# A change to a kernel

A Trainium2 kernel in raw Bass. Each change is traced through the code before it is run; then its result is given, and at the end why.

## The inputs

From the reference program:

~~~python
D_MODEL = 2048
BATCH = 1
SEQ = 256
DEPTH = 1
N_BRANCH = 4
BRANCH_WIDTH = D_MODEL // 4
LRU_WIDTH = BRANCH_WIDTH
LRU_BLOCKS = 8
LRU_BLOCK_DIM = LRU_WIDTH // LRU_BLOCKS
LRU_CONV = 4
LRU_C = 8.0
POOL_WIDTH = BRANCH_WIDTH
POOL_WINDOWS = (2, 4, 8, 16)
POOL_GROUPS = 4
POOL_GROUP_DIM = POOL_WIDTH // POOL_GROUPS
SCONV_WIDTH = BRANCH_WIDTH
SCONV_K = 3
ATTN_HEADS = 8
HEAD_DIM = BRANCH_WIDTH // ATTN_HEADS
ATTN_WIDTH = ATTN_HEADS * HEAD_DIM
Q_BLOCK = 128
D_FF = 4 * D_MODEL
EPS = 1e-6
IN_SIZES = (LRU_WIDTH, POOL_WIDTH, 3 * SCONV_WIDTH, 3 * ATTN_WIDTH, ATTN_HEADS, N_BRANCH * D_MODEL)
N_IN = sum(IN_SIZES)
HEAD_DIM_2 = 128
DIL_GROUPS = ((128, 1), (512, 4), (2048, 16))
HEADS_PER_DIL_GROUP = 4
N_HEADS_A = HEADS_PER_DIL_GROUP * len(DIL_GROUPS)
N_HEADS_B = 4
WIDTH_A = N_HEADS_A * HEAD_DIM_2
WIDTH_B = N_HEADS_B * HEAD_DIM_2
A_OUT = HEADS_PER_DIL_GROUP * HEAD_DIM_2
D_IN = 3 * WIDTH_A + 3 * WIDTH_B + 2 * D_MODEL
D_FF_2 = 5632
CONV_WIDTH = 3
def setup_inputs(seed=0):
    out = dict(first_inputs(seed))
    for name, value in second_inputs(seed + 1).items():
        if name != "x":
            out[name + "_2"] = value
    return out
def setup_inputs(seed=0):
    import zlib
    import numpy as np
    out = dict(_drawn_inputs(seed))
    spreads = {}
    factors = {'lru_br': 40.266, 'lru_bi': 28.859, 'q_norm_g': 4.137, 'k_norm_g': 4.253, 'conv_b_2': 8.0}
    for name, (base, spread) in spreads.items():
        noise = np.random.default_rng([zlib.crc32(name.encode()), seed]).standard_normal(out[name].shape)
        drawn = base * np.exp(spread * noise) if base else spread * noise
        out[name] = __import__('jax').numpy.asarray(drawn.astype(out[name].dtype))
    for name, factor in factors.items():
        out[name] = (out[name] * factor).astype(out[name].dtype)
    return out
~~~

## The kernel

This version passes the check below. Parts that the changes do not touch are left out, as marked.

~~~python
from contextlib import ExitStack
import numpy as np
import concourse.bass as bass
from concourse import mybir
F32 = mybir.dt.float32
F32R = mybir.dt.float32r
ACT = mybir.ActivationFunctionType
ALU = mybir.AluOpType
AX = mybir.AxisListType
P = 128
S = 256
D = 2048
KT = D // P
BW = 512
BT = BW // P
DFF = 8192
DFF2 = 5632
N_F = 4096
N_G = 4104
HEADS = 8
HD = 64
N_G2 = 6144
SLOTS = 4
GROUPS = 3
EPS = 1e-6
NEG = -1.0e30
RING = 4
TINY = 2.0 ** -116
HD2_SCALE = 128.0 ** -0.5
def param_columns():
    sizes = [("g_mix", 16), ("g_mlp", 16), ("g_mix_pre2", 16), ("g_mix_post2", 16), ("g_ffn_pre2", 16),
             ("g_ffn_post2", 16), ("lru_conv_w", 16), ("lru_conv_b", 4), ("lru_br", 4), ("lru_bi", 4),
             ("lru_lambda", 4), ("pool_scale", 4), ("sconv_w", 12), ("q_g", 1), ("k_g", 1), ("forget_b", 1),
             ("conv_w2", 3 * 88), ("conv_b2", 88)]
    at, cols = 0, {}
    for name, n in sizes:
        cols[name] = at
        at += n
    return cols, at
def slope(head):
    return float(np.float32(2.0) ** np.float32(-8.0 * (head + 1) / (SLOTS * GROUPS)))
# ... lines 42 to 66 left out
class Phase:
    def __init__(self, kind, units, U, ppu, name, quarter=0, group=0, half=0):
        self.kind, self.units, self.U, self.ppu, self.name = kind, units, U, ppu, name
        self.quarter, self.group, self.half = quarter, group, half
        self.piece0 = self.unit0 = self.bodies = 0
        self.count0 = {}
ADDS = {
# ... lines 74 to 85 left out
def plan():
    ph = [Phase("proj", 10, 2, 4, name="proj_a"), Phase("proj", 6, 2, 4, name="proj_b")]
# ... lines 88 to 110 left out
    piece = unit = 0
# ... lines 112 to 114 left out
        x.piece0, x.unit0, x.bodies = piece, unit, x.units // x.U
# ... lines 116 to 120 left out
    return ph
def unit_no(ph, i, j):
    return i * ph.U + (ph.unit0 + j)
def piece_no(ph, i, j, s):
    return i * (ph.U * ph.ppu) + (ph.piece0 + j * ph.ppu + s)
def after(name, ph, i, j):
    adds = ADDS[name][ph.kind][:ph.U]
    return i * sum(adds) + (ph.count0[name] + sum(adds[:j + 1]))
def tiles(buf, at, n=1):
    if isinstance(at, int):
        return buf[:, at:at + n, :]
    return buf[:, bass.ds(at, n), :]
def tile(buf, at):
    return tiles(buf, at).rearrange("p o n -> p (o n)")
def flat3(buf, t):
    return buf[:, t:t + 3, :].rearrange("p o n -> p (o n)").rearrange("p (e n) -> p e n", e=2)
def zview(buf, t):
    return buf[:, t:t + 2, :].rearrange("p o n -> p (o n)")[:, 0:3 * P]
def build(nc, A, out):
    PH = plan()
    BY = {x.name: x for x in PH}
    COL, NPAR = param_columns()
    with ExitStack() as ctx:
        def sb(name, shape, dt=F32):
            return ctx.enter_context(nc.sbuf_tensor(name, shape, dt))
        def sem(name):
            return ctx.enter_context(nc.semaphore(name))
# ... lines 148 to 150 left out
        act_a = sb("act_a", [P, KT, 2 * S], F32R)
        act_b = sb("act_b", [P, KT, 2 * S], F32R)
        G = sb("gates", [P, 32, S])
        PJ = sb("proj", [P, 34, S])
# ... lines 155 to 158 left out
        summ = sb("summ", [P, 2, 2, S])
# ... lines 160 to 164 left out
        ps = ctx.enter_context(nc.psum_tensor("ps_gemm", [P, 2, 2, 2 * S], F32))
        pm = ctx.enter_context(nc.psum_tensor("ps_small", [P, 4, 2 * S], F32))
# ... lines 167 to 180 left out
        resid = PJ[:, 0:KT, :]
        merged_m = PJ[:, KT:2 * KT, :]
        def pcol(name, i=0):
            c = COL[name]
            if isinstance(i, int):
                return par[:, c + i:c + i + 1]
            return par[:, bass.ds(i + c, 1)]
        MERGE_A = ["mix_a0", "gates_a1", "mix_a1", "gates_a2", "mix_a2", "gates_a3"]
        MERGE_B = ["mix_b0", "gates_b1"]
# ... lines 190 to 194 left out
        summed = sem("summed")
        epi_done = sem("epi_done")
        step = {k: sem(k) for k in ADDS}
        scaled, acted, conv_base = step["scaled"], step["acted"], step["conv_base"]
        conv_tap, conv_done = step["conv_tap"], step["conv_done"]
        merged, high_out, squared, sq_added = step["merged"], step["high_out"], step["squared"], step["sq_added"]
# ... lines 201 to 231 left out
        def rows(w):
            return w.rearrange("(t p) n -> p t n", p=P)
        W = {k: rows(A[k]) for k in ("w_in", "w_branch", "w_out", "w_mlp_up", "w_mlp_down", "w_in_2",
# ... lines 235 to 277 left out
        def slot(ph, j, s):
            return (j * ph.ppu + s) % RING
        def over(eng, body, start, end):
            if end - start > 1:
                with eng.Fori(start, end) as i:
                    body(i)
            elif end > start:
                body(start)
        def skewed(eng, pending, ph, pieces, epilogue, started=False, once=None):
            U, last = ph.U, ph.bodies - 1
            if not started:
                pieces(ph, 0, 0)
            if pending:
                pending()
            def body(i):
                for j in range(U):
                    if j + 1 < U:
                        pieces(ph, i, j + 1)
                    else:
                        pieces(ph, i + 1, 0)
                    if once and isinstance(i, int) and i == 0 and j == 0:
                        once()
                    epilogue(ph, i, j)
            if once:
                assert last > 0
                body(0)
            over(eng, body, 1 if once else 0, last)
            for j in range(U - 1):
                pieces(ph, last, j + 1)
                epilogue(ph, last, j)
            return lambda: epilogue(ph, last, U - 1)
        def fed(pending, phases, piece, epilogue, ended):
            for ph in phases:
                for i in range(ph.bodies):
                    for j in range(ph.U):
                        for s in range(ph.ppu):
                            piece(ph, i, j, s)
                            if s == ph.ppu - 1:
                                if pending:
                                    pending()
                                pending = (lambda ph=ph, i=i, j=j: epilogue(ph, i, j))
                            yield
            ended.append(pending)
        def take(stream, n=None):
            for _ in stream if n is None else range(n):
                if n is not None:
                    next(stream, None)
        def bank(ph, j):
            return (ph.unit0 + j) % 2
        def end_piece(ph, i, j):
            return piece_no(ph, i, j, ph.ppu - 1) + 1 + RING
        def dst_tile(ph, i, j):
            q, n, u = ph.quarter, ph.name, i * ph.U + j
            if n == "proj_b":
                return u * 2 + 20
            if n.startswith("slots0"):
                return u * 2 + (16 if n.endswith("end") else 0)
            if n.startswith("slots1"):
                return u * 2 + (16 if n.endswith("end") else 0) + 18
            if n.startswith("gates_b"):
                return u * 2 + 12
            if ph.kind == "gate":
                return i * 4 + 2 * j
            if ph.kind.startswith("branch4"):
                return i * 2 + 4 * q
            if ph.kind.startswith("branch2"):
                return i * 4 + (8 * ph.half + 2 * (j // 2))
            if ph.kind == "upconv":
                return i * 2
            return u * 2
        def proj_tiles(ph, t0):
            if ph.name.startswith("proj"):
                return tiles(PJ, t0, 2)
            if isinstance(t0, int) and t0 >= 32:
                return tiles(PJ, t0 - 32 + 16, 2)
            return tiles(G, t0, 2)
        def slot_tile(half, k):
            t = 18 * half + k
            return G[:, t, :] if t < 32 else PJ[:, t - 32 + 16, :]
        def group_bank(q, g):
            if q == 0:
                return pm[:, 2, g * P:g * P + P]
            return pm[:, g // 2, (g % 2) * S:(g % 2) * S + S]
        def by_query(t, q):
            flat = PJ[:, t:t + 5, :].rearrange("p o n -> p (o n)")
            if q == 0:
                return flat[:, 0:3 * P].rearrange("p (g n) -> p g n", g=GROUPS)
            return flat[:, 3 * P:9 * P].rearrange("p (g n) -> p g n", g=GROUPS)
        def probs(q):
            return by_query(25, q)
        def probs_t(q):
            return by_query(20, q)
        block = ctx.enter_context(nc.Block())
        @block.sync
        def _(sp):
            sp.sem_inc(split_done, RING)
            for b in range(4):
                sp.dma_start(tiles(G, 4 * b, 4), x_v[:, 4 * b:4 * b + 4, :]).then_inc(in_x[b], 16)
            sp.dma_start(par[:], A["params"]).then_inc(in_par, 16)
            sp.dma_start(common[:], A["common"]).then_inc(in_common, 16)
            for ph in PH:
                def body(i, ph=ph):
                    for j in range(ph.U):
                        for s in range(ph.ppu):
                            n, at = piece_no(ph, i, j, s), slot(ph, j, s)
                            src = source(ph, i, j, s)
                            kn = src.shape[1]
                            sp.wait_ge(split_done, n + 1)
                            sp.dma_start(raw[:, at, 0:kn * S].rearrange("p (t n) -> p t n", t=kn),
                                         src).then_inc(raw_full[at], 16)
                over(sp, body, 0, ph.bodies)
            fin = BY["ple_gate"]
            for u in range(8):
                sp.wait_ge(epi_done, fin.unit0 + u + 1 + 2)
                sp.dma_start(out_v[:, 2 * u:2 * u + 2, :], tiles(PJ, 2 * u, 2)).then_inc(stored, 16)
            sp.wait_ge(stored, 8 * 16)
        @block.tensor
        def _(pe):
            pe.sem_inc(w_used, RING)
            def high(t):
                return t[:, 0:S]
            def piece(ph, x_in, need, i, j, s):
                n, g, at = unit_no(ph, i, j), bank(ph, j), slot(ph, j, s)
                kn = 2 if ph.name == "ple" else 4
                if s == 0:
                    pe.wait_ge(summed, n + 1)
                if need:
                    need(i, j, s)
                pe.wait_ge(split_done, piece_no(ph, i, j, s) + 1 + RING)
                for k in range(kn):
                    x = x_in(i, j, 4 * s + k)
                    first = s == 0 and k == 0
                    final = s == ph.ppu - 1 and k == kn - 1
                    for t in range(2):
                        o = k * S + t * P
                        nc.tensor.matmul(ps[:, g, t, :], wh[:, at, o:o + P], x,
                                         start=first, stop=False, skip_group_check=True)
                        last = nc.tensor.matmul(ps[:, g, t, 0:S], wl[:, at, o:o + P], high(x),
                                                start=False, stop=final, skip_group_check=True)
                last.then_inc(w_used, 1)
            def units(ph, x_in, need=None, once=None):
                def body(i):
                    for j in range(ph.U):
                        for s in range(ph.ppu):
                            piece(ph, x_in, need, i, j, s)
                        if once and isinstance(i, int) and i == 0 and j == 0:
                            once()
                if once:
                    body(0)
                over(pe, body, 1 if once else 0, ph.bodies)
            def straight(phases):
                for ph, x_in, need in phases:
                    for i in range(ph.bodies):
                        for j in range(ph.U):
                            for s in range(ph.ppu):
                                piece(ph, x_in, need, i, j, s)
                                yield
            def from_buf(buf):
                return lambda i, j, k: buf[:, k, :]
            def ssq(n, ready, value):
                pe.wait_ge(ready, value)
                if n:
                    pe.wait_ge(rms_ready, n)
                nc.tensor.matmul(pm[:, 3, 0:S], ones, sqacc[:, 0, :], start=True, stop=False)
                nc.tensor.matmul(pm[:, 3, 0:S], ones, sqacc[:, 1, :], start=False, stop=True).then_inc(ssq_ready, 1)
            pe.wait_ge(in_common, 16)
            def need_x(i, j, s):
                pe.wait_ge(lo0, 2 * (s + 1))
# ... lines 446 to 531 left out
                def need_y(i, j, s):
                    pe.wait_ge(y_done, 16)
                units(BY[f"mix_a{q}"], lambda i, j, k: act_b[:, 4 * j + k, :], need_y)
            def after_phase(name, extra=None):
                src = BY[name]
                def need(i, j, s):
                    done = (src.unit0 + min(src.units, 2 * (s + 1))) if src.kind != "upconv" else (
                        src.unit0 + min(src.units, 4 * (s + 1)))
                    if extra:
                        extra(s)
                    pe.wait_ge(epi_done, done + 2)
                return need
            def need_m(i, j, s):
                if s < 3:
                    pe.wait_ge(m_low, 4 * (s + 1))
                else:
                    pe.wait_ge(epi_done, BY["mix_a3"].unit0 + 8 + 2)
# ... lines 549 to 633 left out
                def need_y2(i, j, s):
                    pe.wait_ge(y_done, 24)
                units(BY[f"mix_b{half}"], lambda i, j, k: act_a[:, 4 * (j % 2) + k, :], need_y2)
            def need_m2(i, j, s):
                if s < 2:
                    pe.wait_ge(m_low, 12 + 4 * (s + 1))
                else:
                    pe.wait_ge(epi_done, BY["mix_b1"].unit0 + 8 + 2)
            units(BY["w_out2"], from_buf(act_b), need_m2)
            def need_p(i, j, s):
                pe.wait_ge(p_low, 1)
            units(BY["ple"], from_buf(act_b), need_p)
            ssq(3, sq_added, BY["w_out2"].count0["sq_added"] + 8 + 2)
            def need_pn(first):
                def need(i, j, s):
                    pe.wait_ge(pn_low, first + 4 * (s + 1))
                return need
# ... lines 651 to 659 left out
        def _(act):
            def link(ins):
                chain["act"] += 1
                ins.then_inc(act_chain, 1)
                act.wait_ge(act_chain, chain["act"])
            def piece(ph, i, j, s):
                kn = 2 if ph.name == "ple" else 4
                n, at = piece_no(ph, i, j, s), slot(ph, j, s)
                body_rounds = ph.U * ph.ppu // RING
                rnd = i * body_rounds + (ph.piece0 + j * ph.ppu + s) // RING + 1
                act.wait_ge(raw_full[at], rnd * 16)
                act.wait_ge(w_used, n + 1)
                nc.scalar.copy(wh[:, at, 0:kn * S], raw[:, at, 0:kn * S]).then_inc(high_ready, 1)
            def pieces(ph, i, j):
                for s in range(ph.ppu):
                    piece(ph, i, j, s)
            def apart():
                act.sem_inc(act_gate, 1)
            def epilogue(ph, i, j):
                k, g, n = ph.kind, bank(ph, j), unit_no(ph, i, j)
                act.wait_ge(w_used, end_piece(ph, i, j))
                act.wait_ge(summed, n + 1)
                nc.scalar.copy(bcopy[:, g], ps[:, g, :, S:2 * S]).then_inc(b_copied, 1)
                t0 = dst_tile(ph, i, j)
                if k == "gate":
                    act.wait_ge(scaled, after("scaled", ph, i, j))
                    act.wait_ge(epi_done, n + 2)
                    apart()
                    nc.scalar.activation(tiles(G, t0, 2), summ[:, g], ACT.Sigmoid).then_inc(epi_done, 1)
                elif (k == "branch4s" and j == 3) or (k == "branch2s" and j % 2 == 1):
                    buf = act_a if k == "branch4s" else act_b
                    act.wait_ge(merged, after("merged", ph, i, j))
                    apart()
                    nc.scalar.copy(tiles(buf, t0, 2)[:, :, 0:S], tiles(PJ, t0 + 16, 2)).then_inc(high_out, 1)
                elif k == "resid":
                    gain = "g_mlp" if ph.name == "w_out" else "g_mix_pre2"
                    act.wait_ge(merged, after("merged", ph, i, j))
                    apart()
                    for t in range(2):
                        last = nc.scalar.activation(tile(act_b, t0 + t)[:, 0:S], tile(PJ, t0 + t), ACT.Copy,
                                                    scale=pcol(gain, t0 + t))
                    last.then_inc(high_out, 1)
                    square(tiles(PJ, t0, 2), g, after("squared", ph, i, j))
                elif k == "up":
                    act.wait_ge(acted, after("acted", ph, i, j))
                    apart()
                    nc.scalar.copy(tiles(act_a, t0, 2)[:, :, 0:S], summ[:, g]).then_inc(high_out, 1)
                elif k in ("mix", "accsq"):
                    if k == "mix":
                        act.wait_ge(epi_done, n + 1 + 2)
                    else:
                        act.wait_ge(merged, after("merged", ph, i, j))
                    square(tiles(PJ, t0 + 16, 2), g, after("squared", ph, i, j))
                elif k == "upconv":
                    act.wait_ge(scaled, after("scaled", ph, i, j))
                    if j == 0:
                        act.wait_ge(epi_done, n + 2)
                    c0 = i * 2 + (16 * ph.group + 44 * j)
                    apart()
                    for t in range(2):
                        last = nc.scalar.activation(G[:, 28 + 2 * j + t, :], summ[:, g, t], ACT.Identity,
                                                    scale=pcol("conv_w2", c0 + t + 176), bias=pcol("conv_b2", c0 + t))
                    last.then_inc(conv_base, 1)
                    act.wait_ge(acted, after("acted", ph, i, j))
                    if j == 0:
                        act.wait_ge(epi_done, n + 2)
                        nc.scalar.activation(G[:, 28:30, :], G[:, 28:30, :], ACT.Gelu_apprx_tanh).then_inc(epi_done, 1)
                    else:
                        apart()
                        nc.scalar.copy(tiles(act_b, t0, 2)[:, :, 0:S], G[:, 30:32, :]).then_inc(high_out, 1)
                elif k == "final":
                    act.wait_ge(summed, n + 1 + 2)
                    nc.scalar.activation(summ[:, g], summ[:, g], ACT.Sigmoid).then_inc(acted, 1)
            def square(src, g, value):
                act.wait_ge(sq_added, value)
                apart()
                nc.scalar.activation(sqt[:, g], src, ACT.Square).then_inc(squared, 1)
            def rms(n):
                act.wait_ge(ssq_ready, n + 1)
                if n:
                    act.wait_ge(rstd_ready, n)
                nc.scalar.activation(rms_t, pm[:, 3, 0:S], ACT.Sqrt, scale=1.0 / D, bias=eps_t).then_inc(rms_ready, 1)
            rms_t = rms_buf[:]
            eps_t = stat[:, 64:65]
            act.wait_ge(in_par, 16)
            for b in range(8):
                act.wait_ge(in_x[b // 2], 16)
                if b >= 2:
                    act.wait_ge(sq0_added, b - 1)
                nc.scalar.activation(sqt[:, b % 2], tiles(G, 2 * b, 2), ACT.Square).then_inc(sq0_ready, 1)
                for t in range(2):
                    last = nc.scalar.activation(act_a[:, 2 * b + t, 0:S], G[:, 2 * b + t, :], ACT.Copy,
                                                scale=pcol("g_mix", 2 * b + t))
                last.then_inc(hi0, 1)
            act.wait_ge(zeroed, 1)
            pend = None
            pend = skewed(act, None, BY["proj_a"], pieces, epilogue, once=lambda: rms(0))
            ended = []
            fill = fed(pend, [BY["proj_b"], BY["gates_a0"]], piece, epilogue, ended)
# ... lines 759 to 768 left out
            for c in range(BT):
# ... lines 770 to 792 left out
                act.wait_ge(lru_h, c + 1)
                nc.scalar.copy(act_b[:, c, 0:S], tile(G, 22)).then_inc(y_high, 1)
                act.wait_ge(pool_y, c + 1)
                nc.scalar.copy(act_b[:, 4 + c, 0:S], tile(G, 26)).then_inc(y_high, 1)
                act.wait_ge(sc_y, c + 1)
                nc.scalar.copy(act_b[:, 8 + c, 0:S], tile(G, 28)).then_inc(y_high, 1)
            act.wait_ge(y_done, 12)
            for c in range(BT):
# ... lines 801 to 815 left out
                    last = nc.scalar.activation(sv[:, e, P:3 * P], sv[:, e, P:3 * P], ACT.Exp,
                                                bias=stat[:, 38 + e:39 + e], accum_out=stat[:, 42 + e:43 + e])
                last.then_inc(at_exp, 1)
                act.wait_ge(at_ri, c + 1)
                for e in range(2):
                    nc.scalar.activation(sv[:, e, 0:P], sv[:, e, 0:P], ACT.Copy, scale=stat[:, 60 + e:61 + e])
                    last = nc.scalar.activation(sv[:, e, P:3 * P], sv[:, e, P:3 * P], ACT.Copy,
                                                scale=stat[:, 62 + e:63 + e])
                last.then_inc(at_p, 1)
                take(fill, 4)
                act.wait_ge(at_o, c + 1)
                link(nc.scalar.copy(G[:, 23, :], pm[:, 0, 0:S]))
                nc.scalar.copy(act_b[:, 12 + c, 0:S], G[:, 23, :]).then_inc(y_high, 1)
            take(fill)
            pend = ended.pop()
            def phases(names, pend):
                for n in names:
                    pend = skewed(act, pend, BY[n], pieces, epilogue)
                return pend
            def merge_phases(names, pend, last_gates, buf, n):
                pend = phases(names, pend)
                gates = BY[last_gates]
                pieces(BY[names_last(names)], 0, 0)
                pend()
                act.wait_ge(w_used, end_piece(gates, gates.bodies - 1, gates.U - 1))
                for t in range(n):
                    nc.scalar.copy(buf[:, t, 0:S], PJ[:, 16 + t, :]).then_inc(m_high, 1)
                return skip_first(BY[names_last(names)])
            def names_last(names):
                return names[-1].replace("gates", "mix")
            def skip_first(ph, once=None):
                return skewed(act, None, ph, pieces, epilogue, True, once)
            pend = merge_phases(MERGE_A, pend, "gates_a3", act_a, 12)
            pend = phases(["w_out"], pend)
            pieces(BY["mlp_up0"], 0, 0)
            pend()
            pend = skip_first(BY["mlp_up0"], lambda: rms(1))
            pend = phases(["mlp_down0", "mlp_up1", "mlp_down1", "mlp_up2", "mlp_down2", "mlp_up3", "mlp_down3"], pend)
            pieces(BY["slots0"], 0, 0)
            pend()
            pend = skip_first(BY["slots0"], lambda: rms(2))
            pend = phases(["slots0_end"], pend)
            for half in range(2):
                names, f = ((["slots1", "slots1_end"], (11, 7)), (["stick"], (8, 4)))[half]
                ended = []
                fill = fed(pend, [BY[x] for x in names], piece, epilogue, ended)
                take(fill, 4)
                for e in range(2):
# ... lines 864 to 874 left out
                    link(nc.scalar.copy(PJ[:, 25, :], pm[:, 3, 0:S]))
                    nc.scalar.copy(act_a[:, h, 0:S], PJ[:, 25, :]).then_inc(y_high, 1)
                take(fill)
                pend = ended.pop()
# ... lines 879 to 881 left out
            for h in range(SLOTS):
# ... lines 883 to 894 left out
                link(nc.scalar.copy(PJ[:, 28, :], pm[:, 2, 0:S]))
                nc.scalar.copy(act_a[:, 4 + h, 0:S], PJ[:, 28, :]).then_inc(y_high, 1)
            take(fill)
            pend = merge_phases(MERGE_B, ended.pop(), "gates_b1", act_b, 8)
# ... lines 899 to 902 left out
            act.wait_ge(in_p, 16)
            act.wait_ge(w_used, end_piece(last, last.bodies - 1, last.U - 1))
            nc.scalar.copy(act_b[:, 0:2, 0:S], PJ[:, 32:34, :]).then_inc(p_high, 1)
            pend = skip_first(BY["ple"])
            pieces(BY["ffn_up0"], 0, 0)
            pend()
            def post_norm(n, first, gain, squares):
                rms(n)
                for b in range(8):
                    act.wait_ge(pn_r, first // 2 + b + 1)
                    for t in range(2):
# ... lines 914 to 917 left out
                        else:
                            nc.scalar.copy(act_a[:, k, 0:S], PJ[:, k, :]).then_inc(pn_high, 1)
                    if squares:
                        if b >= 2:
# ... lines 922 to 932 left out
        def _(dve):
            def link(ins):
                chain["dve"] += 1
                ins.then_inc(dve_chain, 1)
                dve.wait_ge(dve_chain, chain["dve"])
            def piece(ph, i, j, s):
                kn = 2 if ph.name == "ple" else 4
                n, at = piece_no(ph, i, j, s), slot(ph, j, s)
                dve.wait_ge(high_ready, n + 1)
                nc.vector.tensor_tensor(wl[:, at, 0:kn * S], raw[:, at, 0:kn * S],
                                        wh[:, at, 0:kn * S].bitcast(F32), ALU.subtract).then_inc(split_done, 1)
            def pieces(ph, i, j):
                for s in range(ph.ppu):
                    piece(ph, i, j, s)
            def low(dst, src, inc):
                nc.vector.tensor_tensor(dst[:, :, S:2 * S], src, dst[:, :, 0:S].bitcast(F32), ALU.subtract).then_inc(inc, 1)
            def epilogue(ph, i, j):
                k, g, n = ph.kind, bank(ph, j), unit_no(ph, i, j)
                t0 = dst_tile(ph, i, j)
                A_half = ps[:, g, :, 0:S]
                s2 = summ[:, g]
                dve.wait_ge(b_copied, n + 1)
                dve.wait_ge(epi_done, n + 1)
                if k in ("mix", "store"):
                    dst = tiles(G, t0, 2) if ph.name == "ple" else tiles(PJ, t0 + 16, 2)
                    nc.vector.tensor_tensor(dst, A_half, bcopy[:, g], ALU.add).then_inc(summed, 1)
                    dve.wait_ge(summed, n + 1 + 2)
                    dve.wait_ge(epi_done, n + 2)
                    dve.sem_inc(epi_done, 1)
                    return
                nc.vector.tensor_tensor(s2, A_half, bcopy[:, g], ALU.add).then_inc(summed, 1)
                if k in ("proj", "gate", "up", "upconv"):
                    dve.wait_ge(summed, n + 1 + 2)
                    r2 = rstd[:].unsqueeze(1).to_broadcast([P, 2, S])
                    if k == "proj":
                        dst = proj_tiles(ph, t0)
                        dve.wait_ge(epi_done, n + 2)
                        nc.vector.tensor_tensor(dst, s2, r2, ALU.mult).then_inc(epi_done, 1)
                        return
                    nc.vector.tensor_tensor(s2, s2, r2, ALU.mult).then_inc(scaled, 1)
                if k.startswith("branch"):
                    nb = 4 if k.startswith("branch4") else 2
                    br = j % nb
                    gate = tiles(G, i * 2 + 4 * br, 2) if nb == 4 else tiles(G, i * 4 + (12 + 8 * br + 2 * (j // 2)), 2)
                    dve.wait_ge(summed, n + 1 + 2)
                    if br == 0:
                        dve.wait_ge(epi_done, n + 2)
                        nc.vector.tensor_tensor(tiles(PJ, t0 + 16, 2), s2, gate, ALU.mult).then_inc(epi_done, 1)
                    else:
                        nc.vector.tensor_tensor(s2, s2, gate, ALU.mult).then_inc(scaled, 1)
                        if br == nb - 1 and k.endswith("s"):
                            dve.wait_ge(high_out, after("high_out", ph, i, j))
                            low(tiles(act_a if nb == 4 else act_b, t0, 2), tiles(PJ, t0 + 16, 2), epi_done)
                elif k == "resid":
                    gain = "g_mlp" if ph.name == "w_out" else "g_mix_pre2"
                    dve.wait_ge(high_out, after("high_out", ph, i, j))
                    dve.wait_ge(epi_done, n + 2)
                    for t in range(2):
                        d = tile(act_b, t0 + t)
                        last = nc.vector.scalar_tensor_tensor(out=d[:, S:2 * S], in0=tile(PJ, t0 + t),
                                                              scalar=pcol(gain, t0 + t), in1=d[:, 0:S].bitcast(F32),
                                                              op0=ALU.mult, op1=ALU.subtract)
                    last.then_inc(epi_done, 1)
                elif k == "up":
                    dve.wait_ge(scaled, after("scaled", ph, i, j))
                    nc.vector.scalar_tensor_tensor(out=s2, in0=s2, scalar=0.0, in1=s2, op0=ALU.max,
                                                   op1=ALU.mult).then_inc(acted, 1)
                    dve.wait_ge(high_out, after("high_out", ph, i, j))
                    dve.wait_ge(epi_done, n + 2)
                    low(tiles(act_a, t0, 2), s2, epi_done)
                elif k == "upconv":
                    dve.wait_ge(conv_base, after("conv_base", ph, i, j))
                    c0 = i * 2 + (16 * ph.group + 44 * j)
                    y = G[:, 28 + 2 * j:30 + 2 * j, :]
                    for tap in (1, 0):
                        sh = 2 - tap
                        for t in range(2):
                            last = nc.vector.scalar_tensor_tensor(
                                out=y[:, t, sh:S], in0=summ[:, g, t, 0:S - sh],
                                scalar=pcol("conv_w2", c0 + t + 88 * tap), in1=y[:, t, sh:S],
                                op0=ALU.mult, op1=ALU.add)
                            if tap:
                                last.then_inc(conv_tap, 1)
                        if tap:
                            dve.wait_ge(conv_tap, after("conv_tap", ph, i, j))
                    if j == 0:
                        last.then_inc(acted, 1)
                    else:
                        last.then_inc(conv_done, 1)
                        dve.wait_ge(conv_done, after("conv_done", ph, i, j))
                        dve.wait_ge(epi_done, n + 2)
                        nc.vector.tensor_tensor(G[:, 30:32, :], G[:, 28:30, :], G[:, 30:32, :],
                                                ALU.mult).then_inc(acted, 1)
                        dve.wait_ge(high_out, after("high_out", ph, i, j))
                        low(tiles(act_b, t0, 2), G[:, 30:32, :], epi_done)
                elif k == "final":
                    dve.wait_ge(acted, after("acted", ph, i, j))
                    nc.vector.tensor_tensor(s2, s2, tiles(G, t0, 2), ALU.mult).then_inc(scaled, 1)
            def recip(n):
                dve.wait_ge(rms_ready, n + 1)
                nc.vector.reciprocal(rstd[:], rms_buf[:]).then_inc(rstd_ready, 1)
                dve.wait_ge(rstd_ready, n + 1)
            dve.sem_inc(summed, 2)
            dve.sem_inc(epi_done, 2)
            nc.vector.memset(stat[:, 64:65], EPS).then_inc(zeroed, 1)
            dve.wait_ge(in_par, 16)
            for b in range(8):
                dve.wait_ge(hi0, b + 1)
                for t in range(2):
                    k = 2 * b + t
                    last = nc.vector.scalar_tensor_tensor(out=act_a[:, k, S:2 * S], in0=G[:, k, :],
                                                          scalar=pcol("g_mix", k), in1=act_a[:, k, 0:S].bitcast(F32),
                                                          op0=ALU.mult, op1=ALU.subtract)
                last.then_inc(lo0, 1)
            def skip_first(ph, once=None):
                return skewed(dve, None, ph, pieces, epilogue, True, once)
            def phases(names, pend):
                for n in names:
                    pend = skewed(dve, pend, BY[n], pieces, epilogue)
                return pend
            pend = skewed(dve, None, BY["proj_a"], pieces, epilogue, once=lambda: recip(0))
            ended = []
            fill = fed(pend, [BY["proj_b"], BY["gates_a0"]], piece, epilogue, ended)
            take(fill, 4)
            dve.wait_ge(epi_done, BY["proj_b"].unit0 + 2)
            dve.wait_ge(in_c1, 21 * 16)
            link(nc.vector.memset(onesrow, 1.0))
            lam = par[:, COL["lru_lambda"]:COL["lru_lambda"] + 4]
            link(nc.vector.tensor_scalar(stat[:, 16:20], lam, -1.0, 0.0, ALU.mult, ALU.max))
            dve.wait_ge(sp_exp, 1)
            link(nc.vector.tensor_tensor(stat[:, 16:20], stat[:, 16:20], stat[:, 8:12], ALU.add))
            nc.vector.tensor_scalar(stat[:, 12:16], stat[:, 16:20], -8.0, None, ALU.mult)
            nc.vector.tensor_scalar(stat[:, 20:21], pcol("q_g"), HD ** -0.5, None, ALU.mult).then_inc(nscale_ready, 1)
            dve.wait_ge(f_logits, 1)
# ... lines 1067 to 1075 left out
            for c in range(BT):
# ... lines 1077 to 1114 left out
                link(nc.vector.scalar_tensor_tensor(out=v, in0=v, scalar=1.0, in1=tile(G, 20), op0=ALU.add,
                                                    op1=ALU.mult))
                nc.vector.tensor_scalar(v, v, -1.0, TINY, ALU.mult, ALU.max).then_inc(lru_sqrt, 1)
                link(nc.vector.tensor_tensor(tile(G, 18), tile(G, 18), u, ALU.mult))
                take(fill, 1)
# ... lines 1120 to 1169 left out
            pend = ended.pop()
            def merge_phases(names, pend, buf, first, n):
                pend = phases(names, pend)
                mix = names[-1].replace("gates", "mix")
                pieces(BY[mix], 0, 0)
                pend()
                for t in range(n):
                    dve.wait_ge(m_high, first + t + 1)
                    low(buf[:, t:t + 1, :], PJ[:, 16 + t:17 + t, :], m_low)
                return skip_first(BY[mix])
# ... lines 1180 to 1312 left out
        def _(pool):
            def link(ins):
                chain["pool"] += 1
                ins.then_inc(pool_chain, 1)
                pool.wait_ge(pool_chain, chain["pool"])
            def add_square(g, wait, value, inc):
                pool.wait_ge(wait, value)
                nc.gpsimd.tensor_tensor(sqacc[:], sqacc[:], sqt[:, g], ALU.add).then_inc(inc, 1)
            def apart():
                pool.sem_inc(pool_gate, 1)
            def epilogue(ph, i, j):
                k, g, n = ph.kind, bank(ph, j), unit_no(ph, i, j)
                t0 = dst_tile(ph, i, j)
                s2 = summ[:, g]
                if k.startswith("branch"):
                    nb = 4 if k.startswith("branch4") else 2
                    if j % nb:
                        pool.wait_ge(scaled, after("scaled", ph, i, j))
                        pool.wait_ge(epi_done, n + 2)
                        d = tiles(PJ, t0 + 16, 2)
                        split = j % nb == nb - 1 and k.endswith("s")
                        apart()
                        nc.gpsimd.tensor_tensor(d, d, s2, ALU.add).then_inc(merged if split else epi_done, 1)
                elif k == "resid":
                    pool.wait_ge(summed, n + 1 + 2)
                    d = tiles(PJ, t0, 2)
                    apart()
                    nc.gpsimd.tensor_tensor(d, d, s2, ALU.add).then_inc(merged, 1)
                    v = after("squared", ph, i, j)
                    pool.wait_ge(sq_added, v + 1)
                    add_square(g, squared, v, sq_added)
                elif k == "accum":
                    pool.wait_ge(summed, n + 1 + 2)
                    d = tiles(PJ, t0 + (16 if ph.name.startswith("ffn") else 0), 2)
                    pool.wait_ge(epi_done, n + 2)
                    apart()
                    nc.gpsimd.tensor_tensor(d, d, s2, ALU.add).then_inc(epi_done, 1)
                elif k == "accsq":
                    pool.wait_ge(summed, n + 1 + 2)
                    d = tiles(PJ, t0 + 16, 2)
                    apart()
                    nc.gpsimd.tensor_tensor(d, d, s2, ALU.add).then_inc(merged, 1)
                    pool.wait_ge(merged, after("merged", ph, i, j))
                    pool.wait_ge(epi_done, n + 2)
                    pool.sem_inc(epi_done, 1)
                    v = after("squared", ph, i, j)
                    pool.wait_ge(sq_added, v + 1)
                    add_square(g, squared, v, sq_added)
                elif k == "mix":
                    v = after("squared", ph, i, j)
                    pool.wait_ge(sq_added, v + 1)
                    add_square(g, squared, v, sq_added)
                elif k == "final":
                    pool.wait_ge(scaled, after("scaled", ph, i, j))
                    d = tiles(PJ, t0, 2)
                    pool.wait_ge(epi_done, n + 2)
                    apart()
                    nc.gpsimd.tensor_tensor(d, d, s2, ALU.add).then_inc(epi_done, 1)
            def run(name):
                ph = BY[name]
                def body(i):
                    for j in range(ph.U):
                        epilogue(ph, i, j)
                over(pool, body, 0, ph.bodies)
            def reset(n):
                if n:
                    pool.wait_ge(ssq_ready, n)
                nc.gpsimd.memset(sqacc[:], 0.0).then_inc(acc_reset, 1)
                pool.wait_ge(acc_reset, n + 1)
# ... lines 1382 to 1411 left out
            pool.wait_ge(y_done, 16)
            pool.dma_start(resid, x_v).then_inc(in_resid, 16)
            pool.dma_start(cbuf[:, 0:1408], A["second"]).then_inc(in_c2, 16)
            for q in range(4):
# ... lines 1416 to 1427 left out
            def post_norm(n, first, squares):
                if squares:
                    reset(n + 1)
                for b in range(9):
                    if b < 8:
                        pool.wait_ge(pn_t, first // 2 + b + 1)
                        d = PJ[:, 2 * b:2 * b + 2, :]
                        nc.gpsimd.tensor_tensor(d, d, summ[:, b % 2], ALU.add).then_inc(pn_r, 1)
                    if b and squares:
                        if b > 1:
                            pool.wait_ge(pn_added, b - 1)
                        add_square((b - 1) % 2, pn_sq, b, pn_added)
# ... lines 1440 to 1445 left out
def kernel(**inputs):
# ... lines 1447 to 1450 left out
    def columns(v):
        v = v.reshape(-1, v.shape[-1] // P, P)
        return v.transpose(2, 0, 1).reshape(P, -1)
# ... lines 1454 to 1473 left out
    A = {k: nc.dram_tensor("in_" + k, v.shape, F32, kind="ExternalInput").ap() for k, v in arrays.items()}
    out = nc.dram_tensor("out_t", (D, S), F32, kind="ExternalOutput").ap()
# ... lines 1476 to 1479 left out
~~~

## The check

Each version is built for the chip and then run in the instruction-level simulator with its race detector on. The run must end, and the outputs must be finite and agree with the reference within bounds. A version can fail by a data race, a semaphore race, a deadlock, NaN or inf, wrong values, a read of memory that it has not written, or a refusal by the build. The simulator fills memory that was never written with NaN and refuses most reads of bytes that still belong to an earlier tile. The race detector takes semaphore waits and drains, with what follows from them, as order. Queue order serves between TensorE's matmuls and transposes, except in the row-tile case below; on another engine it does not order a compute instruction's write after an earlier compute instruction's read, whatever the distance. It also counts as data races, when nothing orders them, two engines on one PSUM bank and 32-partition quadrant, reads included; two matmuls from different row tiles of one tiling mode into one bank and quadrant; and two Pool instructions in which different Q7 cores both read or both write the same 16 partitions, the cores being counted from each operand's start partition. A wait on an engine's compute instruction covers its earlier compute instructions. Most reads of SBUF or PSUM bytes last written under another tensor's name are refused, padding included.

## Change 1, to the kernel above

~~~diff
--- before.py
+++ after.py
@@ -306,6 +306,38 @@
                 pieces(ph, last, j + 1)
                 epilogue(ph, last, j)
             return lambda: epilogue(ph, last, U - 1)
+        def threaded(eng, pending, ph, piece, stages, started=False, once=None):
+            U, last = ph.U, ph.bodies - 1
+            def pieces(i, j):
+                for s in range(ph.ppu):
+                    piece(ph, i, j, s)
+            if not started:
+                pieces(0, 0)
+                if ph.ppu == 1:
+                    pieces(0, 1)
+            if pending:
+                pending()
+            if started or ph.ppu > 1:
+                pieces(0, 1)
+            if once:
+                once()
+            def body(i, end=False):
+                for j in range(U - 1 if end else U):
+                    steps = stages(ph, i, j)
+                    for s in range(max(len(steps), ph.ppu)):
+                        if s < len(steps):
+                            steps[s]()
+                        if s < ph.ppu and (j + 2 < U or not end):
+                            if j + 2 < U:
+                                piece(ph, i, j + 2, s)
+                            else:
+                                piece(ph, i + 1, j + 2 - U, s)
+            over(eng, body, 0, last)
+            body(last, True)
+            def finish():
+                for step in stages(ph, last, U - 1):
+                    step()
+            return finish
         def fed(pending, phases, piece, epilogue, ended):
             for ph in phases:
                 for i in range(ph.bodies):
@@ -710,7 +742,16 @@
                     else:
                         act.wait_ge(merged, after("merged", ph, i, j))
                     square(tiles(PJ, t0 + 16, 2), g, after("squared", ph, i, j))
-                elif k == "upconv":
+                elif k == "final":
+                    act.wait_ge(summed, n + 1 + 2)
+                    nc.scalar.activation(summ[:, g], summ[:, g], ACT.Sigmoid).then_inc(acted, 1)
+            def stages(ph, i, j):
+                if ph.kind != "upconv":
+                    return [lambda: epilogue(ph, i, j)]
+                g, n = bank(ph, j), unit_no(ph, i, j)
+                t0 = dst_tile(ph, i, j)
+                def base():
+                    epilogue(ph, i, j)
                     act.wait_ge(scaled, after("scaled", ph, i, j))
                     if j == 0:
                         act.wait_ge(epi_done, n + 2)
@@ -720,6 +761,7 @@
                         last = nc.scalar.activation(G[:, 28 + 2 * j + t, :], summ[:, g, t], ACT.Identity,
                                                     scale=pcol("conv_w2", c0 + t + 176), bias=pcol("conv_b2", c0 + t))
                     last.then_inc(conv_base, 1)
+                def end():
                     act.wait_ge(acted, after("acted", ph, i, j))
                     if j == 0:
                         act.wait_ge(epi_done, n + 2)
@@ -727,9 +769,7 @@
                     else:
                         apart()
                         nc.scalar.copy(tiles(act_b, t0, 2)[:, :, 0:S], G[:, 30:32, :]).then_inc(high_out, 1)
-                elif k == "final":
-                    act.wait_ge(summed, n + 1 + 2)
-                    nc.scalar.activation(summ[:, g], summ[:, g], ACT.Sigmoid).then_inc(acted, 1)
+                return [base, lambda: None, end]
             def square(src, g, value):
                 act.wait_ge(sq_added, value)
                 apart()
@@ -828,9 +868,13 @@
                 nc.scalar.copy(act_b[:, 12 + c, 0:S], G[:, 23, :]).then_inc(y_high, 1)
             take(fill)
             pend = ended.pop()
+            def one(pend, ph, started=False, once=None):
+                if ph.kind.startswith("branch") or ph.kind in ("upconv", "store") and ph.name != "ffn_down0":
+                    return threaded(act, pend, ph, piece, stages, started, once)
+                return skewed(act, pend, ph, pieces, epilogue, started, once)
             def phases(names, pend):
                 for n in names:
-                    pend = skewed(act, pend, BY[n], pieces, epilogue)
+                    pend = one(pend, BY[n])
                 return pend
             def merge_phases(names, pend, last_gates, buf, n):
                 pend = phases(names, pend)
@@ -844,7 +888,7 @@
             def names_last(names):
                 return names[-1].replace("gates", "mix")
             def skip_first(ph, once=None):
-                return skewed(act, None, ph, pieces, epilogue, True, once)
+                return one(None, ph, True, once)
             pend = merge_phases(MERGE_A, pend, "gates_a3", act_a, 12)
             pend = phases(["w_out"], pend)
             pieces(BY["mlp_up0"], 0, 0)
@@ -970,20 +1014,7 @@
                         nc.vector.tensor_tensor(dst, s2, r2, ALU.mult).then_inc(epi_done, 1)
                         return
                     nc.vector.tensor_tensor(s2, s2, r2, ALU.mult).then_inc(scaled, 1)
-                if k.startswith("branch"):
-                    nb = 4 if k.startswith("branch4") else 2
-                    br = j % nb
-                    gate = tiles(G, i * 2 + 4 * br, 2) if nb == 4 else tiles(G, i * 4 + (12 + 8 * br + 2 * (j // 2)), 2)
-                    dve.wait_ge(summed, n + 1 + 2)
-                    if br == 0:
-                        dve.wait_ge(epi_done, n + 2)
-                        nc.vector.tensor_tensor(tiles(PJ, t0 + 16, 2), s2, gate, ALU.mult).then_inc(epi_done, 1)
-                    else:
-                        nc.vector.tensor_tensor(s2, s2, gate, ALU.mult).then_inc(scaled, 1)
-                        if br == nb - 1 and k.endswith("s"):
-                            dve.wait_ge(high_out, after("high_out", ph, i, j))
-                            low(tiles(act_a if nb == 4 else act_b, t0, 2), tiles(PJ, t0 + 16, 2), epi_done)
-                elif k == "resid":
+                if k == "resid":
                     gain = "g_mlp" if ph.name == "w_out" else "g_mix_pre2"
                     dve.wait_ge(high_out, after("high_out", ph, i, j))
                     dve.wait_ge(epi_done, n + 2)
@@ -1000,10 +1031,32 @@
                     dve.wait_ge(high_out, after("high_out", ph, i, j))
                     dve.wait_ge(epi_done, n + 2)
                     low(tiles(act_a, t0, 2), s2, epi_done)
-                elif k == "upconv":
+                elif k == "final":
+                    dve.wait_ge(acted, after("acted", ph, i, j))
+                    nc.vector.tensor_tensor(s2, s2, tiles(G, t0, 2), ALU.mult).then_inc(scaled, 1)
+            def stages(ph, i, j):
+                k, g, n = ph.kind, bank(ph, j), unit_no(ph, i, j)
+                t0 = dst_tile(ph, i, j)
+                s2 = summ[:, g]
+                def total():
+                    epilogue(ph, i, j)
+                def gated():
+                    nb = 4 if k.startswith("branch4") else 2
+                    br = j % nb
+                    gate = tiles(G, i * 2 + 4 * br, 2) if nb == 4 else tiles(G, i * 4 + (12 + 8 * br + 2 * (j // 2)), 2)
+                    dve.wait_ge(summed, n + 1 + 2)
+                    if br == 0:
+                        dve.wait_ge(epi_done, n + 2)
+                        nc.vector.tensor_tensor(tiles(PJ, t0 + 16, 2), s2, gate, ALU.mult).then_inc(epi_done, 1)
+                    else:
+                        nc.vector.tensor_tensor(s2, s2, gate, ALU.mult).then_inc(scaled, 1)
+                        if br == nb - 1 and k.endswith("s"):
+                            dve.wait_ge(high_out, after("high_out", ph, i, j))
+                            low(tiles(act_a if nb == 4 else act_b, t0, 2), tiles(PJ, t0 + 16, 2), epi_done)
+                c0 = i * 2 + (16 * ph.group + 44 * j)
+                y = G[:, 28 + 2 * (j % 2):30 + 2 * (j % 2), :]
+                def taps():
                     dve.wait_ge(conv_base, after("conv_base", ph, i, j))
-                    c0 = i * 2 + (16 * ph.group + 44 * j)
-                    y = G[:, 28 + 2 * j:30 + 2 * j, :]
                     for tap in (1, 0):
                         sh = 2 - tap
                         for t in range(2):
@@ -1015,19 +1068,20 @@
                                 last.then_inc(conv_tap, 1)
                         if tap:
                             dve.wait_ge(conv_tap, after("conv_tap", ph, i, j))
-                    if j == 0:
-                        last.then_inc(acted, 1)
-                    else:
-                        last.then_inc(conv_done, 1)
+                    last.then_inc(acted if j == 0 else conv_done, 1)
+                def product():
+                    if j:
                         dve.wait_ge(conv_done, after("conv_done", ph, i, j))
                         dve.wait_ge(epi_done, n + 2)
                         nc.vector.tensor_tensor(G[:, 30:32, :], G[:, 28:30, :], G[:, 30:32, :],
                                                 ALU.mult).then_inc(acted, 1)
+                def rest():
+                    if j:
                         dve.wait_ge(high_out, after("high_out", ph, i, j))
                         low(tiles(act_b, t0, 2), G[:, 30:32, :], epi_done)
-                elif k == "final":
-                    dve.wait_ge(acted, after("acted", ph, i, j))
-                    nc.vector.tensor_tensor(s2, s2, tiles(G, t0, 2), ALU.mult).then_inc(scaled, 1)
+                if k == "upconv":
+                    return [total, taps, product, rest]
+                return [total, gated] if k.startswith("branch") else [total]
             def recip(n):
                 dve.wait_ge(rms_ready, n + 1)
                 nc.vector.reciprocal(rstd[:], rms_buf[:]).then_inc(rstd_ready, 1)
@@ -1044,11 +1098,15 @@
                                                           scalar=pcol("g_mix", k), in1=act_a[:, k, 0:S].bitcast(F32),
                                                           op0=ALU.mult, op1=ALU.subtract)
                 last.then_inc(lo0, 1)
+            def one(pend, ph, started=False, once=None):
+                if ph.kind.startswith("branch") or ph.kind in ("upconv", "store") and ph.name != "ffn_down0":
+                    return threaded(dve, pend, ph, piece, stages, started, once)
+                return skewed(dve, pend, ph, pieces, epilogue, started, once)
             def skip_first(ph, once=None):
-                return skewed(dve, None, ph, pieces, epilogue, True, once)
+                return one(None, ph, True, once)
             def phases(names, pend):
                 for n in names:
-                    pend = skewed(dve, pend, BY[n], pieces, epilogue)
+                    pend = one(pend, BY[n])
                 return pend
             pend = skewed(dve, None, BY["proj_a"], pieces, epilogue, once=lambda: recip(0))
             ended = []
~~~

### Trace

1. The hunks, in order.
- New `threaded`: pieces run two units ahead; each stage `s` of unit u is followed by piece `s` of unit u+2. It touches ring slots of `raw`/`wh`/`wl`, `high_ready`, `split_done` and `w_used`.
- ACT `epilogue`: the `upconv` arm moves into `stages` as `base`, an empty step and `end`; other kinds become one step. `G[:, 28:32]`, `conv_base`, `acted`, `high_out`.
- ACT `one`: chooses `threaded` for `branch*`, `upconv` and `store` other than `ffn_down0`; used by `phases` and `skip_first`.
- DVE `epilogue`: the `branch` arm moves to `gated`, the `upconv` arm to `taps`/`product`/`rest`; `total` is what remains of the epilogue.
- DVE `one`, `phases` and `skip_first`: as on ACT. PE, Pool and SP are unchanged.

2. Piece order. Does `threaded` issue each piece once and in sequence? For U=4 with two bodies, the start issues (0,0) and (0,1). Body 0 then issues (0,2), (0,3), (1,0), (1,1) at j=0..3. The end body runs j=0..2 and issues (1,2) and (1,3) at j=0 and 1, and nothing at j=2. `finish` does unit 3. Eight units, all in order. For U=2 the end body runs only j=0, where `j + 2 < U` fails, so no piece is repeated. With `started`, (0,0) was issued by the caller and (0,1) follows. The sequence closes.

3. Ring distance with ppu=4. ACT's piece waits `act.wait_ge(w_used, n + 1)`; `w_used` starts at 4, so piece n needs PE to be through n-4. Piece s of u+2 therefore needs piece s of u+1, whose matmul needs `pe.wait_ge(summed, n + 1)`, that is, unit u-1 summed (`summed` starts at 2). DVE summed u-1 before reaching unit u. This wait closes.

4. The `upconv` stages. ACT order per unit: base, p0, empty, p1, end, p2, p3. DVE order: total, p0, taps, p1, product, p2, rest, p3.
- DVE p0 needs ACT p0, behind `base`, which waits `scaled`, incremented in `total`. Closed.
- `taps` waits `conv_base` from `base`. `end` waits `acted`: for j=0 it comes from `taps`, before DVE p1; for j=1 from `product`, before DVE p2. DVE p1 needs ACT p1, which precedes `end`. Closed.
- `rest` waits `high_out` from ACT `end`, which `acted` has released. Closed.
- Writes to `G[:, 28:30]` by the next pair's `base` wait `epi_done, n + 2`, so the earlier `low` has finished. `summ[:, g]` is rewritten behind `dve.wait_ge(epi_done, n + 1)`, so unit n-2 has finished. No new overlap appears.

5. Branch phases without the split (`k` not ending in "s"). The PE index `act_b[:, 4 * j + k, :]` gives one piece per unit, ppu=1, over four values of j. The ACT step is the `bcopy` copy followed by piece u+2; DVE runs `total`, piece u+2, `gated`. The DVE piece waits `high_ready, n + 1`; ACT reaches that piece after its copy, which needs only `w_used` and `summed` of u-2. Then `gated` follows and Pool adds. These units proceed.

6. The split unit: `branch4s` with j=3. Does DVE's piece between `total` and `gated` still find its ACT partner?
The `kind`/name table in `plan` is partly left out. `need_m` waits for `BY["mix_a3"].unit0 + 8`, so that phase has eight units, two bodies of four. Its `m_low` waits cover only the first three quarters (12 tiles copied by `merge_phases`), so the last quarter of `act_a` has to be split by the phase itself, which is what the `branch4s` arms do. The phase reaches `threaded` through `skip_first` on both engines.

7. Body 0, j=3 by hand. Name the unit u=3 and the next piece to issue piece 5, for (1,1).
- ACT: `steps` has one entry, `epilogue(ph, 0, 3)`. It copies `bcopy`, then meets `act.wait_ge(merged, after("merged", ph, i, j))`. Only afterwards does `piece(ph, 1, 1, 0)` run, with `.then_inc(high_ready, 1)`.
- Pool: the only increment of `merged` for this unit is its add into `PJ`, behind `pool.wait_ge(scaled, after("scaled", ph, i, j))`.
- DVE: `scaled` for j=3 is incremented in `gated`, which is `steps[1]`. Loop trip s=0 does `steps[0]()`, the `total`, and then, since `not end`, `piece(ph, 1, 1, 0)`, whose first line is `dve.wait_ge(high_ready, n + 1)`.
The cycle: DVE's piece 5 waits for ACT's piece 5; that is behind ACT's `merged` wait; Pool's `merged` waits for DVE's `scaled`; `scaled` is behind DVE's piece 5.

8. Can any count break it? `high_ready` gets one increment per ACT piece in order, and `n + 1` counts this very piece, so earlier pieces cannot satisfy it. `merged` has to count this unit's Pool add, because ACT then copies the `PJ` tile that add produces. The `ADDS` table is left out, but that dependency is the purpose of the wait. Ring space does not help either: the missing increment is ACT's own and unissued. The engines run their streams in program order; the Trainium skill's PSUM page states strict FIFO queues for ScalarE, VectorE and GpSimdE.

9. Did the earlier order avoid this? `skewed` issued the next unit's pieces before the whole epilogue on both engines, so DVE's piece never stood between `summed` and `scaled`. The end body also escapes: its j=3 runs in `finish` with no piece. Body 0, however, is always executed (`last` is 1).

10. Other places. `branch2s` has the same shape at odd j and would meet the same cycle later. `store` has one stage on each engine and is sound. No new operand form or buffer is introduced, so there is no refusal on legality.

11. Forecast: the kernel stops in the last first-layer merge phase at body 0, j=3, on every schedule, with DVE on `high_ready`, ACT on `merged` and Pool on `scaled`. Nothing earlier in the changed code was found to race. The failure is a deadlock.

Verdict before the run: it deadlocks (chance of passing: 3 in 100).

### Result

The version deadlocked.

~~~text
DeadlockException: Deadlock detected!
simulate(): machine quiescent with 40 timeline(s) still parked — deadlock:
  core 0 I-12477: parked on SemWait { wait: SyncWait { sync_type: semaphore, id: 115, ant_name: Some("merged"), wait_mode: sem_ge_imm, wait_value: Some(1), wait_reg: None }, receive_overhead_ns: 4 }
  core 0 I-17261: parked on SemWait { wait: SyncWait { sync_type: semaphore, id: 104, ant_name: Some("high_ready"), wait_mode: sem_ge_imm, wait_value: Some(222), wait_reg: None }, receive_overhead_ns: 7 }
  core 0 I-21029: parked on SemWait { wait: SyncWait { sync_type: semaphore, id: 110, ant_name: Some("scaled"), wait_mode: sem_ge_reg, wait_value: None, wait_reg: Some("Pool_tmp_21025") }, receive_overhead_ns: 8 }
  core 0 I-21728: parked on SemWait { wait: SyncWait { sync_type: semaphore, id: 105, ant_name: Some("split_done"), wait_mode: sem_ge_reg, wait_value: None, wait_reg: Some("SP_tmp_704") }, receive_overhead_ns: 0 }
  core 0 I-5057: parked on SemWait { wait: SyncWait { sync_type: semaphore, id: 105, ant_name: Some("split_done"), wait_mode: sem_ge_reg, wait_value: None, wait_reg: Some("PE_tmp_5054") }, receive_overhead_ns: 29 }
[cut]
~~~

## Trying a fix

Step 7 found it: ACT is parked on `merged` at 1, DVE on `high_ready` at 222, Pool on `scaled`; the message is cut. ACT's split must become a second stage, after the piece, matching DVE's `total`, piece, `gated`. The patch mends `branch2s` too (step 10).

~~~diff
--- before.py
+++ after.py
@@ -719,9 +719,4 @@
                     apart()
                     nc.scalar.activation(tiles(G, t0, 2), summ[:, g], ACT.Sigmoid).then_inc(epi_done, 1)
-                elif (k == "branch4s" and j == 3) or (k == "branch2s" and j % 2 == 1):
-                    buf = act_a if k == "branch4s" else act_b
-                    act.wait_ge(merged, after("merged", ph, i, j))
-                    apart()
-                    nc.scalar.copy(tiles(buf, t0, 2)[:, :, 0:S], tiles(PJ, t0 + 16, 2)).then_inc(high_out, 1)
                 elif k == "resid":
                     gain = "g_mlp" if ph.name == "w_out" else "g_mix_pre2"
@@ -747,5 +742,14 @@
                     nc.scalar.activation(summ[:, g], summ[:, g], ACT.Sigmoid).then_inc(acted, 1)
             def stages(ph, i, j):
-                if ph.kind != "upconv":
+                k = ph.kind
+                if (k == "branch4s" and j == 3) or (k == "branch2s" and j % 2 == 1):
+                    def split():
+                        t0 = dst_tile(ph, i, j)
+                        buf = act_a if k == "branch4s" else act_b
+                        act.wait_ge(merged, after("merged", ph, i, j))
+                        apart()
+                        nc.scalar.copy(tiles(buf, t0, 2)[:, :, 0:S], tiles(PJ, t0 + 16, 2)).then_inc(high_out, 1)
+                    return [lambda: epilogue(ph, i, j), split]
+                if k != "upconv":
                     return [lambda: epilogue(ph, i, j)]
                 g, n = bank(ph, j), unit_no(ph, i, j)
~~~

ACT now issues piece u+2 right after its `bcopy` copy, so DVE passes `high_ready`, reaches `gated`, and releases Pool and then ACT's `split`. The piece needs only ring space that PE has freed. No count changes, and `finish` runs both steps. The remaining risk is a fault in the later `upconv` or `ple` phases, which the deadlock kept from running; their printed waits close. Chance of passing: 85 in 100.

The patched version passed the check.

The run confirms that the cycle is gone and that the later phases pass; the patched version was not run on a chip. The sentence "The piece needs only ring space that PE has freed" above is false: the piece also waits `act.wait_ge(raw_full[at], rnd * 16)`, for its load. The patch cures the fault and keeps the two-unit lead, but ACT's split copy now queues behind the next piece. The `branch2s` half was not tested alone.

## Why change 1 failed

The deciding rule is program order within each engine plus unmet waits, and it comes from the code; the Trainium skill's PSUM page gives ScalarE, VectorE and GpSimdE strict FIFO queues. Before the change, `skewed` protected these lines: it issued the next unit's pieces before the whole epilogue on both engines. A chip should hang too (not run).

The trace in hindsight. The forecast was right, by the right cause. Step 7 decided it, following ACT, Pool and DVE round the cycle; step 8 rightly ruled out a rescue by earlier counts. Steps 5, 6 and 8 leaned on left-out `plan` and `ADDS` lines for kinds, pieces per unit and counts. The result agrees with them: `merged` is awaited at the immediate 1, which fits the first split unit, though it does not show the pieces per unit. The second case in step 10, `branch2s`, was not reached by the failing run; the patched version lacks it, since `split` covers both kinds.

To carry over. When the epilogue of either of two engines is cut into stages with shared ring pieces between them, check for each piece that the producing engine issues it before any wait that depends on a stage that the consuming engine runs only after that piece. Do this for every unit kind, the special last-branch unit included.
